# A change to a kernel

A Trainium2 kernel in Tile. Each change is traced through the code before it is run; then its result is given, and at the end why.

## The inputs

From the reference program:

~~~python
D_MODEL = 1024
BATCH = 1
SEQ = 1024
DEPTH = 2
HEAD_DIM = 64
NORM_EPS = 1e-6
A_HEADS = 8
A_WIDTH = A_HEADS * HEAD_DIM
LORA_W = 64
LORA_A = 64
LNX_EPS = 64e-5
B_GROUPS = 8
B_GROUP_DIM = 64
B_WIDTH = B_GROUPS * B_GROUP_DIM
CHUNK = 128
GMLP_LN_EPS = 1e-5
EVEN_MIX = A_WIDTH + B_WIDTH
SHIFT_W = 3 * A_WIDTH + LORA_W + LORA_A
EVEN_IN = SHIFT_W + 2 * B_WIDTH + EVEN_MIX
C_HEADS = 16
C_KV_HEADS = 2
C_GROUP = C_HEADS // C_KV_HEADS
WINDOW = 128
ODD_MIX = C_HEADS * HEAD_DIM
KV_W = C_KV_HEADS * HEAD_DIM
ODD_IN = ODD_MIX + 2 * KV_W + ODD_MIX
N_EVEN = (DEPTH + 1) // 2
N_ODD = DEPTH // 2
kernel_name = "hybrid_rwkv7_gmlp_swa_adaln"
_drawn_inputs = setup_inputs
def setup_inputs(seed: int = 0) -> dict:
    key = jax.random.key(seed)
    ks = jax.random.split(key, 32)
    f32 = jnp.float32
    nrm = lambda k, shape, s: (jax.random.normal(k, shape, f32) * s).astype(f32)
    D = D_MODEL
    return {
        "x": nrm(ks[0], (BATCH, SEQ, D), 1.0),
        "c": nrm(ks[1], (BATCH, D), 1.0),
        "ada_w": nrm(ks[2], (DEPTH, D, 3 * D), 0.2 * D ** -0.5),
        "ada_b": nrm(ks[3], (DEPTH, 3 * D), 0.1),
        "norm_g": 1.0 + nrm(ks[4], (DEPTH, D), 0.02),
        "e_w_in": nrm(ks[5], (N_EVEN, D, EVEN_IN), D ** -0.5),
        "e_mu": jax.random.uniform(ks[6], (N_EVEN, SHIFT_W), f32),
        "e_w0": -0.5 + nrm(ks[7], (N_EVEN, A_WIDTH), 0.5),
        "e_w_up": nrm(ks[8], (N_EVEN, LORA_W, A_WIDTH), 0.5 * LORA_W ** -0.5),
        "e_a0": nrm(ks[9], (N_EVEN, A_WIDTH), 0.5),
        "e_a_up": nrm(ks[10], (N_EVEN, LORA_A, A_WIDTH), 0.5 * LORA_A ** -0.5),
        "e_k_k": 0.85 + nrm(ks[11], (N_EVEN, A_WIDTH), 0.05),
        "e_k_a": 1.0 + nrm(ks[12], (N_EVEN, A_WIDTH), 0.05),
        "e_r_k": nrm(ks[13], (N_EVEN, A_HEADS, HEAD_DIM), 0.1),
        "e_lnx_g": 1.0 + nrm(ks[14], (N_EVEN, A_WIDTH), 0.02),
        "e_lnx_b": nrm(ks[15], (N_EVEN, A_WIDTH), 0.02),
        "e_sg_ln_g": 1.0 + nrm(ks[16], (N_EVEN, B_WIDTH), 0.02),
        "e_sg_ln_b": nrm(ks[17], (N_EVEN, B_WIDTH), 0.02),
        "e_sg_w": nrm(ks[18], (N_EVEN, B_GROUPS, CHUNK, CHUNK), CHUNK ** -0.5),
        "e_sg_b": 1.0 + nrm(ks[19], (N_EVEN, B_GROUPS, CHUNK), 0.02),
        "e_w_out": nrm(ks[20], (N_EVEN, EVEN_MIX, D), EVEN_MIX ** -0.5),
        "o_w_in": nrm(ks[21], (N_ODD, D, ODD_IN), D ** -0.5),
        "o_sinks": nrm(ks[22], (N_ODD, C_HEADS), 0.5),
        "o_w_out": nrm(ks[23], (N_ODD, ODD_MIX, D), ODD_MIX ** -0.5),
        "final_g": 1.0 + nrm(ks[24], (D,), 0.02),
    }
def setup_inputs(seed=0):
    import zlib
    import numpy as np
    out = dict(_drawn_inputs(seed))
    spreads = {}
    factors = {'norm_g': 8.0,
     'e_w0': 28.672,
     'e_w_up': 64.0,
     'e_a0': 3.509,
     'e_a_up': 3.916,
     'e_k_k': 64.0,
     'e_k_a': 8.0,
     'e_r_k': 3.348,
     'e_lnx_g': 64.0,
     'e_lnx_b': 181.674,
     'e_sg_ln_g': 64.0,
     'e_sg_ln_b': 64.0,
     'e_sg_b': 64.0,
     'o_sinks': 200.0,
     'final_g': 22.121,
     'e_sg_w': 3.733,
     'o_w_in': 8.0,
     'o_w_out': 8.0}
    for name, (base, spread) in spreads.items():
        noise = np.random.default_rng([zlib.crc32(name.encode()), seed]).standard_normal(out[name].shape)
        drawn = base * np.exp(spread * noise) if base else spread * noise
        out[name] = __import__('jax').numpy.asarray(drawn.astype(out[name].dtype))
    for name, factor in factors.items():
        out[name] = (out[name] * factor).astype(out[name].dtype)
    return out
~~~

## The kernel

This version passes the check below. Parts that the changes do not touch are left out, as marked.

~~~python
import math
from contextlib import ExitStack
import numpy as np
import concourse.bacc as _bacc
import concourse.bass as bass
import concourse.tile as tile
from concourse import mybir
from concourse._compat import with_exitstack
F32 = mybir.dt.float32
F32R = mybir.dt.float32r
BF16 = mybir.dt.bfloat16
AF = mybir.ActivationFunctionType
# ... lines 13 to 16 left out
P = 128
# ... lines 18 to 39 left out
for _name, _w in (
    ("ident", 128), ("cblk", 128), ("oblk", 128), ("sel", 2), ("mr", 64), ("ma", 64),
    ("lt16", 128), ("m01", 2), ("bm", 2), ("tri", 128), ("alibi", 256),
# ... lines 43 to 49 left out
LAT = {"debt": 0.7, "share": 0.4, "p1": 2.31, "uw": 3.0, "mq": 4.0, "f0": 0.5, "sv0": 4.0, "wo": 2.31, "x1": 6.0, "yf": 7.85, "fetch": 3.85, "unit_norm": 12.0, "c81": 4.0, "qt1": 1.5, "bkt": 1.0, "qt2": 20.0, "qt3": 1.65, "qt4": 1.77, "qt5": 1.2, "qt6": 1.0, "yn": 12.0, "gm_tail1": 1.0, "gm_tail2": 12.0, "lnb": 1.0, "do_ada1": 5.25, "pick1": 0.5, "hop": 1.3, "ada": 8.0}
def _consts():
    c = np.zeros((P, NCON), np.float32)
    def put(name, a):
        c[:, CONSTS[name]:CONSTS[name] + a.shape[1]] = a
# ... lines 55 to 69 left out
    put("m01", np.stack([lane == 0, lane == 1], 1))
# ... lines 71 to 79 left out
def tile_kernel(ctx, tc, x, cons, par, rows, ada, ada0, ew, wup, sgw, sgb, ewo, ow, owo, out, dbg=None):
# ... lines 81 to 90 left out
    def cost(lhsT, rhs):
        n = math.prod(rhs.shape[1:])
        m = math.prod(lhsT.shape[1:])
# ... lines 94 to 99 left out
    def transpose(out, in_, ident):
        clock[0] += 512 / 2400.0
        return nc.tensor.transpose(out, in_, ident)
    V = nc.vector
# ... lines 104 to 106 left out
    wp = ctx.enter_context(tc.tile_pool(name="wp", bufs=2))
# ... lines 108 to 110 left out
    ps = pes.enter_context(tc.tile_pool(name="ps", bufs=2, space=PSUM, reuse_waits="tile"))
# ... lines 112 to 114 left out
        return ps.tile([P, HT], F32, name=name, tag="m", bufs=2)
    def pg(name):
        return ps.tile([P, HT], F32, name=name, tag="g", bufs=1)
    def psc(name):
        return ps.tile([P, HT], F32, name=name, tag="sc", bufs=1)
    def pM():
        return ps.tile([P, HT], F32, name="pM", tag="M", bufs=1)
# ... lines 122 to 137 left out
    V.tensor_scalar(out=ommu, in0=prm[:, COLS["mu"]:COLS["mu"] + 13], scalar1=-1.0, scalar2=1.0, op0=ALU.mult, op1=ALU.add)
    w0h = der[:, 13:17]
    V.tensor_scalar(out=w0h, in0=prm[:, COLS["w0"]:COLS["w0"] + 4], scalar1=0.5, scalar2=None, op0=ALU.mult)
    a0h = der[:, 17:21]
    V.tensor_scalar(out=a0h, in0=prm[:, COLS["a0"]:COLS["a0"] + 4], scalar1=0.5, scalar2=None, op0=ALU.mult)
    kah = der[:, 21:25]
    V.tensor_scalar(out=kah, in0=prm[:, COLS["ka"]:COLS["ka"] + 4], scalar1=0.5, scalar2=None, op0=ALU.mult)
    omka = der[:, 25:29]
    V.tensor_scalar(out=omka, in0=kah, scalar1=-1.0, scalar2=1.0, op0=ALU.mult, op1=ALU.add)
    rkh = der[:, 29:33]
    V.tensor_scalar(out=rkh, in0=prm[:, COLS["rk"]:COLS["rk"] + 4], scalar1=0.5, scalar2=None, op0=ALU.mult)
    lgh = der[:, 33:37]
    V.tensor_scalar(out=lgh, in0=prm[:, COLS["lg"]:COLS["lg"] + 4], scalar1=0.5, scalar2=None, op0=ALU.mult)
    lbh = der[:, 37:41]
    V.tensor_scalar(out=lbh, in0=prm[:, COLS["lb"]:COLS["lb"] + 4], scalar1=0.5, scalar2=None, op0=ALU.mult)
# ... lines 153 to 155 left out
    V.scalar_tensor_tensor(out=cth, in0=cth, scalar=1.0, in1=prm[:, 0:8], op0=ALU.add, op1=ALU.mult)
    V.tensor_scalar(out=cond, in0=cth, scalar1=0.5, scalar2=None, op0=ALU.mult)
# ... lines 158 to 166 left out
        V.tensor_tensor(out=dst, in0=pt[:, 0:nn], in1=prm[:, base:base + nn], op=ALU.add)
# ... lines 168 to 174 left out
        V.tensor_tensor(out=st[:, 2:3], in0=st[:, 0:1], in1=st[:, 1:2], op=ALU.add)
        V.tensor_scalar(out=st[:, 2:3], in0=st[:, 2:3], scalar1=1.0 / D, scalar2=NORM_EPS, op0=ALU.mult, op1=ALU.add)
        G.tensor_tensor(out=st[:, 3:4], in0=st[:, 2:3], in1=nhalf[:, 0:1], op=ALU.pow)
        return st[:, 3:4]
    def h_block(layer, xn, h, c0, pool, pf, bufs, tag):
        hi, lo = h[c0 // HT]
        sl = slice(c0 % HT, c0 % HT + P)
        for g in range(2):
            gs = slice(g * 4, g * 4 + 4)
# ... lines 184 to 194 left out
        raws = [wp.tile([P, 4, P], F32, name="wraw", tag="wraw", bufs=3) for g in range(2)]
# ... lines 196 to 200 left out
    def wsplit(raws, pace=True, E=G):
        hi = wp.tile([P, KC, P], F32R, name="whi", tag="whi", bufs=2)
        lo = wp.tile([P, KC, P], F32R, name="wlo", tag="wlo", bufs=2)
        for g in range(2):
            gs = slice(g * 4, g * 4 + 4)
# ... lines 206 to 241 left out
    BOOST = 1000000
# ... lines 243 to 253 left out
        V.scalar_tensor_tensor(out=dst[:, 1:HT], in0=pt[:, 0:HT - 1], scalar=PC("mu", n), in1=dst[:, 1:HT], op0=ALU.mult, op1=ALU.add)
# ... lines 255 to 259 left out
    def lora_evac(half, pt):
        sl = slice(half * HT, (half + 1) * HT)
# ... lines 262 to 275 left out
    with tc.tile_pool(name="st0", bufs=1, side="right", reuse_waits="tile") as sp, tc.manual_schedule(engines={nc.tensor.engine}):
# ... lines 277 to 295 left out
        def wpiece(i, g):
            gs = slice(g * 4, g * 4 + 4)
# ... lines 298 to 301 left out
        def ada_first(q):
# ... lines 303 to 317 left out
            ks2 = slice(2 * q, 2 * q + 2)
# ... lines 319 to 341 left out
        pts = [pproj("p0"), pproj("p1"), pM(), ps.tile([P, HT], F32, name="py", tag="y", bufs=1)]
# ... lines 343 to 392 left out
    gl = gls.enter_context(tc.tile_pool(name="gl", bufs=1, reuse_waits="tile"))
    res = ExitStack()
    u0 = res.enter_context(tc.tile_pool(name="u0", bufs=1, side="right", reuse_waits="tile"))
    rsol = res.enter_context(tc.tile_pool(name="rsol", bufs=1, side="right", reuse_waits="tile"))
    rcon = rsol.tile([P, NC1 - NC0], F32, name="rcon")
# ... lines 398 to 400 left out
    Z = rsol.tile([P, 8, P], F32, name="Z")
# ... lines 402 to 405 left out
    rows2 = (slice(0, 64), slice(64, 128))
    def utile(u, shape, name):
        return (u1 if u % 2 else u0).tile(shape, F32, name=name, tag=name, bufs=1)
    def tmp(nm, tag="t", bufs=5):
        return (lp if tag == "tp" else rt).tile([P, HT], F32, name=nm, tag=tag, bufs=bufs)
    def norm_scale(pt, sq, scale, eps, op0, op1, nm, pool):
        S.activation(sq, pt, AF.Square)
        st = pool.tile([P, 8], F32, name="ns" + nm, tag="ns" + nm, bufs=2)
        V.tensor_reduce(out=st, in_=sq.rearrange("p (a b) -> p a b", b=64), axis=AX.X, op=ALU.add)
        V.tensor_scalar(out=st, in0=st, scalar1=scale, scalar2=eps, op0=op0, op1=op1)
        iv = pool.tile([P, 8], F32, name="ni" + nm, tag="ni" + nm, bufs=2)
        G.tensor_tensor(out=iv, in0=st, in1=nhalf[:, 0:8], op=ALU.pow)
        V.tensor_tensor(out=sq.rearrange("p (a b) -> p a b", b=64), in0=pt.rearrange("p (a b) -> p a b", b=64), in1=iv.unsqueeze(2).to_broadcast([P, 8, 64]), op=ALU.mult)
    def front(un):
        j, half = un // 2, un % 2
        kS, rS, vS = ks.pop(un)
        ls = slice(half * HT, (half + 1) * HT)
        cj = slice(j * P, (j + 1) * P)
# ... lines 424 to 440 left out
        V.tensor_tensor(out=f, in0=kS, in1=f, op=ALU.mult)
# ... lines 442 to 447 left out
            transpose(pt[:, b * P:(b + 1) * P], kkn[:, b * P:(b + 1) * P], ident)
        sq = tmp("sqk")
        norm_scale(pt, sq, 1e-24, None, ALU.max, ALU.bypass, "k", rt)
        yield LAT["unit_norm"]
        pb = pm("kb")
        for b in range(4):
            transpose(pb[:, b * P:(b + 1) * P], sq[:, b * P:(b + 1) * P], ident)
        S.activation(kkn, pb, AF.Copy)
        kk8 = c8(kkn)
        f8 = c8(f)
        e28 = c8(E2)
        BK = rsol.tile([P, 8, P], F32, name="BK", tag="BK", bufs=1)
        V.tensor_tensor(out=BK[0:64, :, 64:128], in0=f8[0:64], in1=e28[0:64], op=ALU.mult)
        V.tensor_tensor(out=BK[64:128, :, 0:64], in0=f8[64:128], in1=e28[64:128], op=ALU.mult)
        V.scalar_tensor_tensor(out=tha, in0=tha, scalar=1.0, in1=E2, op0=ALU.add, op1=ALU.mult)
        aE8 = c8(tha)
        V.scalar_tensor_tensor(out=BK[0:64, :, 0:64], in0=kk8[0:64], scalar=0.5, in1=aE8[0:64], op0=ALU.mult, op1=ALU.mult)
        V.scalar_tensor_tensor(out=BK[64:128, :, 64:128], in0=kk8[64:128], scalar=0.5, in1=aE8[64:128], op0=ALU.mult, op1=ALU.mult)
        qb = tmp("qb")
        S.activation(qb, rS, AF.Copy, scale=rkh[:, j:j + 1])
        G.tensor_tensor(out=qb, in0=qb, in1=f, op=ALU.mult)
        qh = [rt.tile([P, HT], F32R, name="qh", tag="t", bufs=5) for n in range(2)]
        S.activation(qh[0], qb, AF.Copy)
        G.tensor_tensor(out=qh[1], in0=qb, in1=qh[0].bitcast(F32), op=ALU.subtract)
        pre[0] = un + 1
        yield lambda: scanned[0] >= un - 1
        AR = utile(un, [P, 2, 8, 64], "AR")
        e18 = c8(E1)
        V.scalar_tensor_tensor(out=AR[:, 0, :, 1:64], in0=kk8[:, :, 1:64], scalar=-1.0, in1=e18[:, :, 0:63], op0=ALU.mult, op1=ALU.mult)
        V.tensor_scalar(out=AR[:, 0, :, 0:1], in0=kk8[:, :, 0:1], scalar1=-1.0, scalar2=None, op0=ALU.mult)
        G.tensor_tensor(out=AR[:, 1, :, :], in0=c8(rS), in1=e18, op=ALU.mult)
        dC = lp.tile([P, 8], F32, name="dC", tag="dC", bufs=3)
        G.tensor_copy(dC.unsqueeze(2), e18[:, :, 63:64])
        us[un] = dict(AR=AR, BK=BK, dC=dC)
        solvable[0] = un + 1
        yield LAT["f0"]
        SV = utile(un, [P, 8, 2, 64], "SV")
        pv = pm("vn")
        for q in range(4):
            mm(pv[:, q * P:(q + 1) * P], lhsT=vS[:, q * P:(q + 1) * P], rhs=cblk, start=True, stop=True)
        pv4 = pv.rearrange("p (q e v) -> p q e v", q=4, e=2)
        S.activation(SV[64:128, 0:8:2, 0, :], pv4[0:64, :, 0, :], AF.Copy)
        S.activation(SV[64:128, 1:8:2, 0, :], pv4[64:128, :, 0, :], AF.Copy)
        S.activation(SV[0:64, 0:8:2, 1, :], pv4[0:64, :, 1, :], AF.Copy)
        S.activation(SV[0:64, 1:8:2, 1, :], pv4[64:128, :, 1, :], AF.Copy)
        yield LAT["c81"]
        BR = utile(un, [P, 8, 2, 2, 64], "BR")
        for g in range(2):
            pt = pm("bkt")
            for i in range(4):
                transpose(pt[:, i * P:(i + 1) * P], BK[:, g * 4 + i, :], ident)
            yield LAT["bkt"]
            S.activation(BR[:, g * 4:g * 4 + 4, :, 0, :], pt.rearrange("p (c e k) -> p c e k", c=4, e=2), AF.Copy)
        PA = utile(un, [P, 8, 2, 64], "PA")
        pt = pm("an")
        for i in range(4):
            transpose(pt[:, i * P:(i + 1) * P], AR[:, 0, 2 * i:2 * i + 2, :], ident)
        p4 = pt.rearrange("p (i e k) -> p i e k", i=4, e=2)
        for e in range(2):
            for cp in range(2):
                S.activation(PA[rows2[e], cp:8:2, 1, :], p4[rows2[cp], :, e, :], AF.Copy)
        us[un].update(SV=SV, BR=BR, PA=PA)
        scannable[0] = un + 1
        pq = pm("bon")
        for n in range(2):
            mm(pq, lhsT=oblr, rhs=qh[n], start=n == 0, stop=n == 1)
        yield lambda: posted[0] >= un - 1
        bv = lp.tile([P, HT], F32, name="bv", tag="bv", bufs=2)
        V.tensor_tensor(out=bv, in0=pq, in1=vS, op=ALU.mult)
        us[un].update(bv=bv)
    def solve(un):
        AR, BK = us[un]["AR"], us[un].pop("BK")
        yield LAT["sv0"]
# ... lines 521 to 531 stand in the diff
            cg = slice(g * 4, g * 4 + 4)
            pts = [pm("A"), pM()]
            for i in range(4):
                c = g * 4 + i
                for hd in range(2):
                    hs = rows2[hd]
                    mm(pts[hd][:, i * P:(i + 1) * P], lhsT=BK[hs, c, :], rhs=AR[hs, :, c, :], start=True, stop=True)
            for hd in range(2):
                os = rows2[1 - hd]
                p4 = pts[hd].rearrange("p (c t) -> p c t", t=P)
                V.tensor_tensor(out=BR[:, cg, hd, 1, :], in0=p4[:, :, 64:128], in1=mr4, op=ALU.mult)
                V.tensor_tensor(out=AV[os, cg, :], in0=p4[os, :, 0:64], in1=ma4[os], op=ALU.mult)
                b0 = hd * 64
                for qd in range(2):
                    rows = slice(b0 + qd * 32, b0 + qd * 32 + 32)
                    ac = qd * 32
                    S.activation(Dgv[rows, cg, :, :], p4[rows, :, ac:ac + 32].rearrange("p c (b t) -> p c b t", b=2), AF.Copy)
# ... lines 549 to 562 stand in the diff
            nc_ = i // 2 + 1
# ... lines 564 to 575 stand in the diff
        pt = pm("p1")
        for c in range(8):
            for e in range(2):
                mm(pt[rows2[e], c * 64:c * 64 + 64], lhsT=AV[rows2[1 - e], c, :], rhs=SV[rows2[1 - e], c, e, :], start=True, stop=True, tile_position=(64 - e * 64, e * 64))
        S.activation(PA[:, :, 0, :], pt.rearrange("p (c v) -> p c v", c=8), AF.Copy)
        yield LAT["qt2"]
        p1 = pM()
        p2 = p1[:, 256:384].rearrange("p (c t) -> p c t", t=16)
        for c in range(8):
# ... lines 585 to 599 stand in the diff
            rs = slice(qd * 32, qd * 32 + 32)
            zc = qd * 32
            if qd % 2:
                V.tensor_copy(Z[rs, :, zc:zc + 32], Zq[rs])
            else:
                S.activation(Z[rs, :, zc:zc + 32], Zq[rs], AF.Copy)
        yield LAT["qt4"]
        p1 = pM()
        p1v = p1.rearrange("p (c t) -> p c t", t=64)
        for c in range(8):
# ... lines 610 to 616 stand in the diff
        for c in range(8):
            for hd in range(2):
                a, b = hd * 64, hd * 64 + 32
                mm(p1v[a:a + 32, c, 32:64], lhsT=M1[b:b + 32, c, :], rhs=Zq[b:b + 32, c, :], start=True, stop=True, tile_position=(b, a))
        S.activation(Z[0:32, :, 32:64], p1v[0:32, :, 32:64], AF.Copy)
        S.activation(Z[64:96, :, 96:128], p1v[64:96, :, 32:64], AF.Copy)
        yield LAT["qt6"]
    def prep(un):
        u = us[un]
        AR, SV, BR, PA, dC = (u[k] for k in ("AR", "SV", "BR", "PA", "dC"))
        for g in range(2):
            cg = slice(g * 4, g * 4 + 4)
            pt = pm("uw")
            for i in range(4):
                mm(pt[:, i * P:(i + 1) * P], lhsT=Z[:, g * 4 + i, :], rhs=PA[:, g * 4 + i, :, :], start=True, stop=True)
            p4 = pt.rearrange("p (c a v) -> p c a v", c=4, a=2)
            S.activation(PA[:, cg, 1, :], p4[:, :, 1, :], AF.Copy)
            S.activation(SV[0:64, cg, 0, :], p4[0:64, :, 0, :], AF.Copy)
            S.activation(SV[64:128, cg, 1, :], p4[64:128, :, 0, :], AF.Copy)
        wdone[0] = un + 1
        yield LAT["uw"]
        for g in range(2):
            cg = slice(g * 4, g * 4 + 4)
            pt = pm("mq")
            for i in range(4):
                for e, hs in enumerate(rows2):
                    mm(pt[hs, i * P:(i + 1) * P], lhsT=PA[hs, g * 4 + i, 1, :], rhs=BR[hs, g * 4 + i, e, :, :], start=True, stop=True)
            p4 = pt.rearrange("p (c a v) -> p c a v", c=4, a=2)
            V.tensor_tensor(out=AR[:, 0, cg, :], in0=p4[:, :, 0, :], in1=i2.unsqueeze(1).to_broadcast([P, 4, 64]), op=ALU.add)
            V.tensor_tensor(out=AR[:, 1, cg, :], in0=p4[:, :, 1, :], in1=AR[:, 1, cg, :], op=ALU.add)
        pn = pm("pn")
        for c in range(8):
            for e, hs in enumerate(rows2):
                mm(pn[hs, c * 64:c * 64 + 64], lhsT=BR[:, c, e, 0, :], rhs=SV[:, c, e, :], start=True, stop=True)
        V.tensor_tensor(out=PA[:, :, 0, :], in0=pn.rearrange("p (c v) -> p c v", c=8), in1=dC.unsqueeze(2).to_broadcast([P, 8, 64]), op=ALU.mult)
        yield LAT["mq"]
    def scan(un):
        half, u = un % 2, us[un]
        AR, SV, BR, PA, dC = (u[k] for k in ("AR", "SV", "BR", "PA", "dC"))
        if half:
            V.tensor_copy(PA[:, 0, 1, :], Sst)
        else:
            V.tensor_copy(PA[:, 1, 1, :], PA[:, 0, 0, :])
        yield LAT["hop"]
        pc = psc("chain")
        for c in range(1 - half, 8 - half):
            yc = slice(c * 64, c * 64 + 64)
            for hs in rows2:
                mm(pc[hs, yc], lhsT=AR[hs, 0, c, :], rhs=PA[hs, c, 1, :], start=True, stop=True)
            V.scalar_tensor_tensor(out=PA[:, c + 1, 1, :] if c < 7 else Sst, in0=pc[:, yc], scalar=dC[:, c:c + 1], in1=PA[:, c, 0, :], op0=ALU.mult, op1=ALU.add)
            if c == 4:
                py = ps.tile([P, HT], F32, name="py", tag="y", bufs=1)
                for i in range(8):
                    for e, hs in enumerate(rows2):
                        mm(py[hs, i * 64:i * 64 + 64], lhsT=BR[:, i, e, 1, :], rhs=SV[:, i, e, :], start=i == 0, stop=False)
            if c < 7:
                yield LAT["hop"]
        for c in range(1 - half, 8):
            for hs in rows2:
                mm(py[hs, c * 64:c * 64 + 64], lhsT=AR[hs, 1, c, :], rhs=PA[hs, c, 1, :], start=False, stop=c == 7)
        return py
    def post(un, py):
        j, bv = un // 2, us[un]["bv"]
        sq = tmp("sqy", "tp", 2)
        norm_scale(py, sq, 1.0 / 64, LNX_EPS, ALU.mult, ALU.add, "y", lp)
        yield LAT["yn"]
        pb = pm("yt")
        for b in range(4):
            transpose(pb[:, b * P:(b + 1) * P], sq[:, b * P:(b + 1) * P], ident)
        yc = tmp("yc", "tp", 2)
        y4 = yc.rearrange("p (b c t) -> p b c t", b=4, c=2)
        p4 = pb.rearrange("p (b e t) -> p b e t", b=4, e=2)
        for e in range(2):
            for cp in range(2):
                S.activation(y4[rows2[e], :, cp, :], p4[rows2[cp], :, e, :], AF.Copy)
        V.scalar_tensor_tensor(out=bv, in0=yc, scalar=lgh[:, j:j + 1], in1=bv, op0=ALU.mult, op1=ALU.add)
    def silu2(pt, th):
        S.activation(th, pt, AF.Tanh, scale=0.5)
        V.scalar_tensor_tensor(out=th, in0=th, scalar=1.0, in1=pt, op0=ALU.add, op1=ALU.mult)
    tri = gl.tile([P, P], F32, name="tri")
    nc.scalar.dma_start(out=tri, in_=cons[:, NC1:NC2])
    def ghalf(nm, tag, bufs):
        return gl.tile([P, HT], F32, name=nm, tag=tag, bufs=bufs)
    def gm_consts(j):
        sgwt = gl.tile([P, 2, P], F32, name="sgwt", tag="sgwt", bufs=1)
        nc.scalar.dma_start(out=sgwt, in_=sgw[:, 2 * j:2 * j + 2, :])
        lnb = gl.tile([P, P], F32, name="lnb", tag="lnb", bufs=1)
        nc.scalar.dma_start(out=lnb, in_=rows[3, j * P:(j + 1) * P].partition_broadcast(P))
        bst = gl.tile([P, P], F32, name="bst", tag="bst", bufs=1)
        for g in range(2):
            nc.scalar.dma_start(out=bst[g * 64:g * 64 + 64, :], in_=sgb[2 * j + g, :].partition_broadcast(64))
        return sgwt, lnb, bst
    def gm_tail(j, half, vT):
        sgwt, lnb, bst = gmc[j]
        yield LAT["gm_tail1"]
        if half == 0:
            paced(G.tensor_tensor(out=sgwt, in0=sgwt, in1=tri.unsqueeze(1).to_broadcast([P, 2, P]), op=ALU.mult))
        vn = gl.tile([P, 4, 2, 64], F32, name="vn", tag="vn", bufs=1)
        pv = pg("gvn")
        for i in range(4):
            mm(pv[:, i * P:(i + 1) * P], lhsT=vT[:, i * P:(i + 1) * P], rhs=cblk, start=True, stop=True)
        sq = ghalf("gsq", "gt", 3)
        S.activation(sq, pv, AF.Square)
        st = gl.tile([P, 8], F32, name="gst", tag="gst", bufs=2)
        V.tensor_reduce(out=st, in_=sq.rearrange("p (a d) -> p a d", d=64), axis=AX.X, op=ALU.add)
        V.tensor_scalar(out=st, in0=st, scalar1=1.0 / 64, scalar2=GMLP_EPS, op0=ALU.mult, op1=ALU.add)
        rs = gl.tile([P, 8], F32, name="grs", tag="grs", bufs=2)
        G.tensor_tensor(out=rs, in0=st, in1=nhalf[:, 0:8], op=ALU.pow)
        vg = vn.rearrange("p b g d -> p (b g) d")
        V.tensor_tensor(out=vg, in0=pv.rearrange("p (a d) -> p a d", d=64), in1=rs.unsqueeze(2).to_broadcast([P, 8, 64]), op=ALU.mult)
        yield LAT["gm_tail2"]
        yield lambda: (j, half) in gated_u
        if half == 0:
            pb = pg("lnb")
            for g in range(2):
                mm(pb[g * 64:g * 64 + 64, 0:P], lhsT=lnb[:, g * 64:g * 64 + 64], rhs=sgwt[:, g, :], start=True, stop=True)
            V.tensor_tensor(out=bst, in0=pb[:, 0:P], in1=bst, op=ALU.add)
            yield LAT["lnb"]
        ut = gated_u.pop((j, half))
        px = pg("mix")
        for i in range(4):
            for g in range(2):
                mm(px[g * 64:g * 64 + 64, i * P:(i + 1) * P], lhsT=vn[:, i, g, :], rhs=sgwt[:, g, :], start=True, stop=True)
        mx = ghalf("mx", "gt", 3)
        V.scalar_tensor_tensor(out=mx.rearrange("p (b t) -> p b t", t=P), in0=px.rearrange("p (b t) -> p b t", t=P), scalar=PC("sg", j), in1=bst.unsqueeze(1).to_broadcast([P, 4, P]), op0=ALU.mult, op1=ALU.add)
        V.tensor_tensor(out=ut, in0=mx, in1=ut, op=ALU.mult)
        nc.sync.dma_start(out=y0d[:, 4 + j, half * HT:(half + 1) * HT], in_=ut)
    def do_ada(layer, part):
        for n in range(2):
            acc = ghalf("adacc", "gt", 3)
            c0 = part * D + n * HT
            for k in range(KC):
                raw = gl.tile([P, HT], F32, name="araw", tag="araw", bufs=1)
                nc.sync.dma_start(out=raw, in_=ada[layer, k * P:(k + 1) * P, c0:c0 + HT])
                yield LAT["do_ada1"]
                if k:
                    op = V.scalar_tensor_tensor(out=acc, in0=raw, scalar=cond[:, k:k + 1], in1=acc, op0=ALU.mult, op1=ALU.add)
                else:
                    op = V.tensor_scalar(out=acc, in0=raw, scalar1=cond[:, 0:1], scalar2=None, op0=ALU.mult)
                paced(op)
            yield LAT["ada"]
            if part < 2:
                ada_cols(layer, acc, part, n * 4, 4, pg)
            else:
                pt = pg("adag")
                mm(pt[0:1, :], lhsT=ones[:, 0:1], rhs=acc, start=True, stop=True)
                S.activation(acc[0:1, :], pt[0:1, :], AF.Copy)
# ... lines 764 to 770 stand in the diff
            silu2(pt, gz)
            gzs[2 * j + half] = gz
        return f
    def u_evac(j):
        def f(half, pt):
            uts[j, half] = ghalf("uT", "uT", 2)
            S.activation(uts[j, half], pt, AF.Copy, scale=0.5)
        return f
    def zg_evac(j):
        def f(half, pt):
            gz = ghalf("ggz", "gt", 3)
            silu2(pt, gz)
            ut = uts.pop((j, half))
            G.tensor_tensor(out=ut, in0=gz, in1=ut, op=ALU.mult)
            gated_u[j, half] = ut
        return f
    tailq = []
    def v_evac(j):
        def f(half, pt):
            vT = ghalf("vT", "gt", 3)
            S.activation(vT, pt, AF.Copy)
            tailq.append(gm_tail(j, half, vT))
        return f
    jobs = []
    for j in range(4):
        def zok(j=j):
            return posted[0] >= 2 * j and fronts[0] >= min(j + 1, ZF)
        jobs.append((21 + j, z_evac(j), zok))
    for j in range(4):
        def ok(j=j):
            return fronts[0] >= 2 * j - 1
        for n in (4 + j, j, 8 + j) if j else ():
            jobs.append((n, krv_evac(n, j), ok))
    for j in range(4):
        def gok(j=j):
            return tails[0] >= 2 * j and fronts[0] >= min(j + 1, 3)
        for n, e in ((17 + j, v_evac(j)), (13 + j, u_evac(j)), (25 + j, zg_evac(j))):
            jobs.append((n, e, gok))
    def stream():
        def pick():
            for i, job in enumerate(jobs):
                if job[2]():
                    jobs.pop(i)
                    if 17 <= job[0] < 21:
                        gmc[job[0] - 17] = gm_consts(job[0] - 17)
                    return job[1], wfetch(ew[job[0]]), job[0]
            return None
        for i in range(4):
            if i == 1:
                cur = pick()
            pt = yield from gproj(ws[i], 1)
            FIRST[i][1](1, pt)
            if i == 1:
                w = wsplit(cur[1])
        while cur:
            nxt = pick()
            pt = yield from gproj(w, 0)
            cur[0](0, pt)
            if nxt:
                wn = wsplit(nxt[1])
            pt = yield from gproj(w, 1)
            if cur[2] < 12:
                yield lambda: (solvable, pre, fronts)[cur[2] // 4][0] >= 2 * (cur[2] % 4)
            cur[0](1, pt)
            while jobs and nxt is None:
                nxt = pick()
                if nxt is None:
                    yield LAT["pick1"]
                else:
                    yield LAT["fetch"]
                    wn = wsplit(nxt[1])
            cur = nxt
            if cur:
                w = wn
        done["h1"] = new_h()
    def prioritised(gen, offset):
        val = None
        while True:
            with tc.high_priority(offset=offset):
                try:
                    val = next(gen)
                except StopIteration:
                    return
            yield val
    def fronts_thread():
        for un in range(8):
            yield lambda: len(ks.get(un, ())) == 3 and solving[0] >= un
            yield from prioritised(front(un), BOOST)
            fronts[0] = un + 1
    def solve_thread():
# ... lines 861 to 866 stand in the diff
        scanned[0] = un + 1
        threads.append([1, post_gen(un, py), clock[0], None])
    def post_gen(un, py):
        yield from prioritised(post(un, py), BOOST)
        yield lambda: un in gzs
        j, half = un // 2, un % 2
        gz = gzs.pop(un)
        V.scalar_tensor_tensor(out=gz, in0=us.pop(un)["bv"], scalar=lbh[:, j:j + 1], in1=gz, op0=ALU.add, op1=ALU.mult)
        nc.sync.dma_start(out=y0d[:, j, half * HT:(half + 1) * HT], in_=gz)
        posted[0] = un + 1
    def prep_thread():
        for un in range(8):
            yield lambda: solved[0] > un
            yield from prioritised(prep(un), BOOST)
            prepped[0] = un + 1
    def scan_thread():
        for un in range(8):
            yield lambda: prepped[0] > un
            yield from prioritised(scan_gen(un), 2 * BOOST)
    def tail_thread():
        while tails[0] < 8:
            yield lambda: bool(tailq)
            yield from tailq.pop(0)
            tails[0] += 1
    def ada_thread():
        yield lambda: fronts[0] >= 1
        for layer, part in ((1, 0), (1, 1), (0, 2), (1, 2)):
            yield from do_ada(layer, part)
        done["ada"] = True
    x1d = dp.tile([T, D], F32, name="x1d")
    done = {}
    stored = [0]
    def wo0_thread():
        wo = done["wo0"] = []
        pool = None
        def alloc(i):
            if i < 6:
                return [rt.tile([P, HT], F32R, name="wo", tag="krv" if i < 3 else "t", bufs=6 if i < 3 else 5) for n in range(2)] if i < 5 else \
                    [rt.tile([P, HT], F32R, name="wo", tag=t, bufs=b) for t, b in (("t", 5), ("wupt", 1))]
            if i == 6:
                t = rt.tile([P, 2, HT], F32R, name="wo", tag="lora")
                return [t[:, 0, :], t[:, 1, :]]
            return [pool.tile([P, HT], F32R, name="wo", tag="wo", bufs=18) for n in range(2)]
        yield lambda: fronts[0] == 8
        for i in range(16):
            if i == 7:
                yield lambda: wdone[0] == 8 and scanned[0] >= 7
                res.close()
                pool = wes.enter_context(tc.tile_pool(name="woB", bufs=1, side="right", reuse_waits="tile"))
            raw = wp.tile([P, HT], F32, name="woraw", tag="wraw", bufs=3)
            nc.sync.dma_start(out=raw, in_=ewo[i // 2 * P:(i // 2 + 1) * P, i % 2 * HT:(i % 2 + 1) * HT])
            yield LAT["wo"]
            hi, lo = alloc(i)
            wo.append((hi, lo))
            a = S.activation(hi, raw, AF.Copy)
            b = (V if i % 2 else G).tensor_tensor(out=lo, in0=raw, in1=hi.bitcast(F32), op=ALU.subtract)
            paced(a, b)
        done["wo"] = True
    def x1_tail(b, x1):
        for n in range(2):
            nc.sync.dma_start(out=x1d[b * P:(b + 1) * P, n * HT:(n + 1) * HT], in_=x1[n])
        r = rms_scale(x1, gl, pg)
        for n in range(2):
            V.tensor_scalar(out=x1[n], in0=x1[n], scalar1=r, scalar2=None, op0=ALU.mult)
        yield LAT["x1"]
        h_block(1, x1, done["h1"], b * P, gl, pm, 3, "gt")
        stored[0] += 1
    def out0_thread():
        yield lambda: "h1" in done and "wo" in done and "ada" in done and posted[0] >= 7 and tails[0] >= 7
        gate = []
        for n in range(2):
            ns = slice(n * HT, (n + 1) * HT)
            g, b = gl.tile([P, HT], F32, name="gate", tag="uT", bufs=2), gl.tile([P, HT], F32, name="gateb", tag="gt", bufs=3)
            nc.scalar.dma_start(out=g, in_=gated[0, ns].partition_broadcast(P))
            nc.scalar.dma_start(out=b, in_=rows[0, ns].partition_broadcast(P))
            V.tensor_tensor(out=g, in0=g, in1=b, op=ALU.add)
            gate.append(g)
        wo = done["wo0"]
        def fetch(b):
            raws = [wp.tile([P, 4, P], F32, name="wraw", tag="wraw", bufs=3) for g in range(2)]
            for g in range(2):
                nc.sync.dma_start(out=raws[g], in_=y0d[:, g * 4:g * 4 + 4, b * P:(b + 1) * P])
            return raws
        nxt = fetch(0)
        yield LAT["yf"]
        for b in range(NB):
            if nxt is None:
                yield lambda: posted[0] == 8 and tails[0] == 8
                nxt = fetch(b)
                yield LAT["yf"]
            yh, yl = wsplit(nxt, True, V)
            nxt = None
            if b + 1 < NB and (b + 1 < 4 or posted[0] == 8 and tails[0] == 8):
                nxt = fetch(b + 1)
            yield lambda: stored[0] >= b - 1
            xt = [lp.tile([P, HT], F32, name="xr", tag=t, bufs=2) for t in ("bv", "gz")]
            for n in range(2):
                nc.scalar.dma_start(out=xt[n], in_=x[b * P:(b + 1) * P, n * HT:(n + 1) * HT])
            for n in range(2):
                ns = slice(n * HT, (n + 1) * HT)
                pt = pproj("op")
                for k in range(KC):
                    for m, (u, w) in enumerate(((yh, 0), (yh, 1), (yl, 0))):
                        mm(pt, lhsT=u[:, k, :], rhs=wo[2 * k + n][w], start=(k == 0 and m == 0), stop=(k == KC - 1 and m == 2))
                        yield 0.0
                V.tensor_tensor(out=pt, in0=pt, in1=gate[n], op=ALU.mult)
                V.tensor_tensor(out=xt[n], in0=pt, in1=xt[n], op=ALU.add)
            threads.append([3, x1_tail(b, xt), clock[0], None])
            if b == NB - 2:
                raws = wfetch(ow[8])
        done["w8"] = wsplit(raws)
        raws = wfetch(ow[9])
        yield lambda: stored[0] >= 4
        done["k0"] = yield from gproj(done["w8"], 0, done["h1"])
# ... lines 981 to 987 stand in the diff
        while threads:
            threads.sort(key=lambda t: t[0])
            live = []
            for t in threads:
                if t[3] is not None and t[3]():
                    t[3], t[2] = None, clock[0]
                if t[3] is None:
                    live.append(t)
            assert live, "no thread can go on"
            ready = [t for t in live if t[2] <= clock[0] + 1e-9]
            go = next((t for t in ready if t[0] >= 6), None) if debt > LAT["debt"] else None
            go = go or (ready[0] if ready else None)
            if go is None:
                go = min(live, key=lambda t: t[2])
                debt = max(0.0, debt - (go[2] - clock[0]))
                clock[0] = go[2]
            t0 = clock[0]
            try:
                v = next(go[1])
            except StopIteration:
                threads.remove(go)
                continue
            debt = max(0.0, debt + (clock[0] - t0) * (LAT["share"] if go[0] < 6 else -1.0))
            if callable(v):
                go[3] = v
            else:
                go[2] = clock[0] + v
    with tc.manual_schedule(engines={nc.tensor.engine}):
        drive()
    wes.close()
    rfs.close()
    gls.close()
    les.close()
    pes.close()
    if "x1" in dbg:
        nc.sync.dma_start(out=dbg["x1"], in_=x1d)
    h = done["h1"]
    ps = ctx.enter_context(tc.tile_pool(name="ps1", bufs=2, space=PSUM, reuse_waits="tile"))
    def p1(tag):
        return ps.tile([P, HT], F32, name="p" + tag, tag=tag, bufs=2)
    ypl = ctx.enter_context(tc.tile_pool(name="ypl", bufs=1, side="right", reuse_waits="tile"))
    y = ypl.tile([P, KC, T], F32, name="y1")
    at = ctx.enter_context(tc.tile_pool(name="at", bufs=1, side="right", reuse_waits="tile"))
    nsink = at.tile([P, 16], F32, name="nsink")
    nc.scalar.dma_start(out=nsink, in_=rows[4, 0:16].partition_broadcast(P))
    V.tensor_scalar(out=nsink, in0=nsink, scalar1=-1.0, scalar2=None, op0=ALU.mult)
    alibi = at.tile([P, 2 * P], F32, name="alibi")
    nc.scalar.dma_start(out=alibi, in_=cons[:, NC2:NCON])
    KH = [at.tile([P, T], F32R, name=f"KH{g}") for g in range(2)]
    KL = [at.tile([P, T], F32R, name=f"KL{g}") for g in range(2)]
    for half in range(2):
        sl = slice(half * HT, (half + 1) * HT)
        pt = proj(done["w8"], h, half) if half else done["k0"]
        for g in range(2):
            a = slice(g * 64, g * 64 + 64)
            o = slice(64 - g * 64, 128 - g * 64)
            S.activation(KH[g][a, sl], pt[a, :], AF.Copy)
            V.tensor_tensor(out=KL[g][a, sl], in0=pt[a, :], in1=KH[g][a, sl].bitcast(F32), op=ALU.subtract)
            V.tensor_copy(KH[g][o, sl], KH[g][a, sl].bitcast(F32))
            V.tensor_copy(KL[g][o, sl], KL[g][a, sl].bitcast(F32))
    VV = at.tile([P, NB, 2, 2, 64], F32R, name="VV")
    for half in range(2):
        vt = at.tile([P, HT], F32, name="vt", tag="zth", bufs=2)
        S.activation(vt, proj(done["w9"], h, half) if half else done["v0"], AF.Copy)
        pt = p1("T")
        for i in range(4):
            transpose(pt[:, i * P:(i + 1) * P], vt[:, i * P:(i + 1) * P], ident)
        p5 = pt.rearrange("p (b g d) -> p b g d", b=4, g=2)
        vb = slice(half * 4, half * 4 + 4)
        for g in range(2):
            S.activation(VV[:, vb, g, 0, :], p5[:, :, g, :], AF.Copy)
            V.tensor_tensor(out=VV[:, vb, g, 1, :], in0=p5[:, :, g, :], in1=VV[:, vb, g, 0, :].bitcast(F32), op=ALU.subtract)
    N1 = 4
    def attend(n, half, Q, bias):
        g = n // 4
        for i2 in range(2):
            po = ps.tile([P, 2, 2, P], F32, name="po", tag="O", bufs=2)
            for i1 in range(2):
# ... lines 1066 to 1070 left out
                pS3 = p1("S").rearrange("p (e k) -> p e k", e=2)
                Sx = at.tile([P, 2, 2 * P + 2], F32, name="Sx", tag="Sx", bufs=5)
                nm = at.tile([P, 2], F32, name="nm", tag="nm", bufs=4)
                sm = at.tile([P, 2], F32, name="sm", tag="sm", bufs=4)
                G.tensor_copy(Sx[:, :, 2 * P:2 * P + 1], nsink[:, 2 * n:2 * n + 2].unsqueeze(2))
# ... lines 1076 to 1078 left out
                for e in range(2):
                    hd = 2 * n + e
                    V.tensor_tensor_reduce(out=Sx[:, e, off:2 * P], in0=pS3[:, e, 0:nk], in1=bias[e][:, off:], scale=1.0,
                                           scalar=nsink[:, hd:hd + 1], op0=ALU.add, op1=ALU.min, accum_out=nm[:, e:e + 1])
                pr = Sx
                for e in range(2):
                    S.activation(pr[:, e, off:2 * P + 1], Sx[:, e, off:2 * P + 1], AF.Exp, bias=nm[:, e:e + 1], scale=-1.0, accum_out=sm[:, e:e + 1])
# ... lines 1086 to 1090 left out
                pT = p1("T")
# ... lines 1092 to 1098 left out
                ks = slice(2 - nkb, 2)
# ... lines 1100 to 1107 left out
            ysl = slice(half * HT + i2 * 2 * P, half * HT + (i2 + 1) * 2 * P)
# ... lines 1109 to 1115 left out
    def zgate(n, w, half):
        sl = slice(half * HT, (half + 1) * HT)
# ... lines 1118 to 1120 left out
        V.scalar_tensor_tensor(out=y[:, n, sl], in0=th, scalar=1.0, in1=pt, op0=ALU.add, op1=ALU.mult)
    def qproj(n, w, half):
        pt = proj(w, h, half)
        Q = []
        for e in range(2):
            a = slice(e * 64, e * 64 + 64)
            o = slice(64 - e * 64, 128 - e * 64)
# ... lines 1128 to 1153 left out
    for n in range(KC):
        bias = biases(n)
        for half in range(2 if n < N1 else 1):
            with tc.high_priority(offset=BOOST):
# ... lines 1158 to 1164 left out
            raw = wp.tile([P, HT], F32, name="wraw", tag="wraw", bufs=3)
# ... lines 1166 to 1169 left out
    for n in range(N1, KC):
        with tc.high_priority(offset=BOOST):
# ... lines 1172 to 1175 left out
    def half_tiles(name, tag, bufs, src, dt=F32):
        ts = [at.tile([P, HT], dt, name=name, tag=tag, bufs=bufs) for n in range(2)]
        for n in range(2):
            nc.scalar.dma_start(out=ts[n], in_=src(slice(n * HT, (n + 1) * HT)))
# ... lines 1180 to 1183 left out
        V.tensor_tensor(out=gate[n], in0=gate[n], in1=gb[n], op=ALU.add)
    fg = half_tiles("fg", "zth", 2, lambda ns: rows[2, ns].partition_broadcast(P))
    for b in range(NB):
        sl = slice(b * P, (b + 1) * P)
# ... lines 1188 to 1190 left out
        V.tensor_tensor(out=yl, in0=y[:, :, sl], in1=yh.bitcast(F32), op=ALU.subtract)
# ... lines 1192 to 1209 left out
        V.tensor_scalar(out=st[:, 0:1], in0=st[:, 0:1], scalar1=1.0 / D, scalar2=NORM_EPS, op0=ALU.mult, op1=ALU.add)
# ... lines 1211 to 1221 left out
def _layout(i):
# ... lines 1223 to 1234 left out
    def tiles(w):
        n = w.shape[1] // P
# ... lines 1237 to 1252 left out
def kernel(**inputs):
    from concourse.bass_utils import run_bass_kernel_spmd as _run
    arrays = _layout(inputs)
    nc = _bacc.Bacc("TRN2", target_bir_lowering=False, num_devices=1)
    args = {
        k: nc.dram_tensor(k, a.shape, mybir.dt.from_np(a.dtype), kind="ExternalInput").ap()
# ... lines 1259 to 1265 left out
~~~

## The check

Each version is built for the chip and then run in the instruction-level simulator with its race detector on. The run must end, and the outputs must be finite and agree with the reference within bounds. A version can fail by a data race, a semaphore race, a deadlock, NaN or inf, wrong values, a read of memory that it has not written, or a refusal by the build. The simulator fills memory that was never written with NaN and refuses most reads of bytes that still belong to an earlier tile. Tile gives a tile its slot at its first write; tiles of one tag take their slots in the order in which the code first writes them, while other ready work may be reordered; a deadlock over slots is found when the kernel is built.

## Change 1, to the kernel above

~~~diff
--- before.py
+++ after.py
@@ -521,11 +521,11 @@
         yield lambda: scannable[0] > un
         SV, BR, PA = (us[un][k] for k in ("SV", "BR", "PA"))
         AV = rsol.tile([P, 8, 64], F32, name="AV", tag="AV", bufs=1)
-        def qt(nm, shape=(16, 16)):
-            return rsol.tile([P, *shape], F32, name=nm, tag="q", bufs=5)
-        Dg = qt("Dg")
+        def qt(nm, tag, shape=(16, 16), bufs=1):
+            return rsol.tile([P, *shape], F32, name=nm, tag=tag, bufs=bufs)
+        Dg = qt("Dg", "Dg")
         Dgv = Dg.rearrange("p (b c) t -> p c b t", b=2)
-        N21 = rsol.tile([P, 8, 32], F32, name="N21", tag="N21", bufs=1)
+        N21 = rsol.tile([P, 8, 32], F32, name="N21", tag="N21", bufs=2)
         mr4 = RC("mr", 64).unsqueeze(1).to_broadcast([P, 4, 64])
         ma4 = RC("ma", 64).unsqueeze(1).to_broadcast([P, 4, 64])
         for g in range(2):
@@ -549,14 +549,15 @@
                 S.activation(N21[b0:b0 + 32, cg, :], p4[b0:b0 + 32, :, 32:64], AF.Copy)
             yield LAT["qt1"]
         solving[0] = un + 1
-        LN = rsol.tile([P, 16, 32], F32, name="LN", tag="LN", bufs=1)
-        V.transpose(LN, Dg.rearrange("p x t -> p t x").unsqueeze(2).to_broadcast([P, 16, 2, 16]))
         LT = rsol.tile([P, 16, 8], F32, name="LT", tag="LT", bufs=1)
         S.activation(LT.rearrange("p a b -> p (a b)"), RC("lt16", 128), AF.Copy)
         m01 = RC("m01", 2)
-        Lf = qt("Lf")
-        V.tensor_scalar(out=Lf, in0=LN[:, :, 0:16], scalar1=m01[:, 0:1], scalar2=None, op0=ALU.mult)
-        V.scalar_tensor_tensor(out=Lf, in0=LN[:, :, 16:32], scalar=m01[:, 1:2], in1=Lf, op0=ALU.mult, op1=ALU.add)
+        Lf = qt("Lf", "Lf")
+        for x in (slice(0, 8), slice(8, 16)):
+            LN = qt("LN", "LN", (8, 32))
+            V.transpose(LN, Dg[:, :, x].rearrange("p x t -> p t x").unsqueeze(2).to_broadcast([P, 8, 2, 16]))
+            V.tensor_scalar(out=Lf[:, x, :], in0=LN[:, :, 0:16], scalar1=m01[:, 0:1], scalar2=None, op0=ALU.mult)
+            V.scalar_tensor_tensor(out=Lf[:, x, :], in0=LN[:, :, 16:32], scalar=m01[:, 1:2], in1=Lf[:, x, :], op0=ALU.mult, op1=ALU.add)
         V.memset(Lf.rearrange("p a b -> p (a b)")[:, 0:256:17], 1.0)
         LTt = LT.rearrange("p i c -> p c i")
         for i in range(1, 16):
@@ -564,12 +565,12 @@
             pr = rsol.tile([P, 8, 16], F32, name="pr", tag="pr", bufs=1)
             V.tensor_tensor(out=pr[:, 0:nc_, 0:i + 1], in0=Lf[:, i:i + 1, 0:i + 1].to_broadcast([P, nc_, i + 1]), in1=LTt[:, 0:nc_, 0:i + 1], op=ALU.mult)
             V.tensor_reduce(out=LT[:, i, 0:nc_], in_=pr[:, 0:nc_, 0:i + 1], axis=AX.X, op=ALU.add)
-        Tm = qt("Tm")
+        Tm = qt("Tm", "LN")
         V.transpose(Tm.rearrange("p x (k r) -> p k r x", r=2), LTt.unsqueeze(2).to_broadcast([P, 8, 2, 16]))
-        ZT = qt("ZT", (8, 32))
+        ZT = qt("ZT", "Z3", (8, 32), 3)
         V.tensor_tensor(out=ZT.rearrange("p c (b t) -> p b c t", b=2), in0=Tm.rearrange("p (b c) t -> p b c t", b=2),
                         in1=RC("bm", 2).unsqueeze(2).unsqueeze(3).to_broadcast([P, 2, 8, 16]), op=ALU.mult)
-        Zq = qt("Zq", (8, 32))
+        Zq = qt("Zq", "Z3", (8, 32), 3)
         V.transpose(Zq, ZT)
         Df = Dg.rearrange("p x t -> p (x t)")
         yield LAT["p1"]
@@ -585,15 +586,20 @@
             for qd in range(4):
                 a = qd * 32
                 mm(p1[a:a + 32, c * 32:c * 32 + 32], lhsT=Df[a:a + 16, 112 + c * 16:144 + c * 16], rhs=ZT[a:a + 16, c, :], start=True, stop=True, tile_position=(a, a))
-        M0 = qt("M0", (8, 32))
+        M0 = qt("M0", "Z3", (8, 32), 3)
         S.activation(M0, p1[:, 0:256].rearrange("p (c t) -> p c t", t=32), AF.Copy)
+        us[un].update(N21=N21, Zq=Zq, M0=M0, p2=p2)
+    def invert(un):
+        N21, Zq, M0, p2 = (us[un].pop(k) for k in ("N21", "Zq", "M0", "p2"))
+        def qt(nm, tag, shape=(16, 16), bufs=1):
+            return rsol.tile([P, *shape], F32, name=nm, tag=tag, bufs=bufs)
         yield LAT["qt3"]
         for c in range(8):
             for qd in range(4):
                 a = qd * 32
                 mm(p2[a:a + 32, c, :], lhsT=M0[a:a + 32, c, :], rhs=Zq[a:a + 32, c, 16:32], start=True, stop=True, tile_position=(a, a))
         V.tensor_tensor(out=Zq[:, :, 16:32], in0=Zq[:, :, 16:32], in1=p2, op=ALU.add)
-        Tq = qt("Tq", (8, 32))
+        Tq = qt("Tq", "Z3", (8, 32), 3)
         V.transpose(Tq, Zq)
         yield lambda: wdone[0] >= un
         for qd in range(4):
@@ -610,7 +616,7 @@
             for hd in range(2):
                 a, b = hd * 64, hd * 64 + 32
                 mm(p1v[b:b + 32, c, 0:32], lhsT=N21[a:a + 32, c, :], rhs=Tq[a:a + 32, c, :], start=True, stop=True, tile_position=(a, b))
-        M1 = qt("M1", (8, 32))
+        M1 = N21
         S.activation(M1[32:64], p1v[32:64, :, 0:32], AF.Copy)
         S.activation(M1[96:128], p1v[96:128, :, 0:32], AF.Copy)
         yield LAT["qt5"]
@@ -764,7 +770,7 @@
                 nc.sync.dma_start(out=gated[layer:layer + 1, n * HT:(n + 1) * HT], in_=acc[0:1, :])
     us, gzs, uts, gated_u, gmc = {}, {}, {}, {}, {}
     solving, solved, fronts, posted, tails, scanned = [0], [0], [0], [0], [0], [0]
-    solvable, pre, scannable, wdone, prepped = [0], [0], [0], [0], [0]
+    halved, solvable, pre, scannable, wdone, prepped = [0], [0], [0], [0], [0], [0]
     def z_evac(j):
         def f(half, pt):
             gz = lp.tile([P, HT], F32, name="gz", tag="gz", bufs=2)
@@ -861,6 +867,11 @@
         for un in range(8):
             yield lambda: solvable[0] > un
             yield from prioritised(solve(un), BOOST)
+            halved[0] = un + 1
+    def invert_thread():
+        for un in range(8):
+            yield lambda: halved[0] > un
+            yield from prioritised(invert(un), BOOST)
             solved[0] = un + 1
     def scan_gen(un):
         py = yield from scan(un)
@@ -981,7 +992,7 @@
         done["w9"] = wsplit(raws)
         done["v0"] = yield from gproj(done["w9"], 0, done["h1"])
     wes = ExitStack()
-    threads = [[0, scan_thread(), 0.0, None], [1, prep_thread(), 0.0, None], [1, solve_thread(), 0.0, None], [2, fronts_thread(), 0.0, None],
+    threads = [[0, scan_thread(), 0.0, None], [1, prep_thread(), 0.0, None], [1, invert_thread(), 0.0, None], [1, solve_thread(), 0.0, None], [2, fronts_thread(), 0.0, None],
                [4, tail_thread(), 0.0, None], [5, ada_thread(), 0.0, None], [6, stream(), 0.0, None], [5, wo0_thread(), 0.0, None], [7, out0_thread(), 0.0, None]]
     def drive():
         clock[0] = debt = 0.0
~~~

### Trace

1. The hunks, in order.
- 521: `qt` takes its own tag and `bufs` instead of tag "q" with 5 slots. `Dg` gets tag "Dg" (1 slot). `N21` goes from 1 slot to 2.
- 549: `LN` [P,16,32] becomes two [P,8,32] tiles of tag "LN" (1 slot), one per slice `x`. `Lf` gets tag "Lf".
- 564: `Tm` joins tag "LN". `ZT` and `Zq` use tag "Z3" (3 slots).
- 585: `M0` uses "Z3". `solve` ends after `M0`. The rest becomes `invert`, which receives `N21, Zq, M0, p2`. `p2` is a view of PSUM tile `p1`, tag "M", 1 slot. `Tq` uses "Z3".
- 610: `M1` is now the tile `N21`.
- 764, 861, 981: counter `halved`, new `invert_thread`, listed at priority 1 before `solve_thread`.

2. SBUF per partition. Before: q 5×1024 + LN 2048 + N21 1024 = 8192 B. After: Dg 1024 + Lf 1024 + LN 1024 + Z3 3072 + N21 2048 = 8192 B. No growth.

3. Is the split transpose the same computation? `Dg` is [p, x, t]. `Dg[:, :, x]` slices the last axis, and `"p x t -> p t x"` puts it first. The input is [P, 8, 2, 16], 256 elements, equal to `LN` [P, 8, 32]. Each index of the sliced axis forms one 32×32 block, so slice 0:8 gives old rows `LN[:, 0:8]` and slice 8:16 gives old rows 8:16. Each pass writes `Lf[:, x, :]` with `tensor_scalar` before `scalar_tensor_tensor` reads it. All 16 rows are written before the memset. The values are unchanged.

4. Tag "LN", one slot: LN#0, LN#1, `Tm`, all written and read by V in code order. LN#0's two readers precede LN#1's write. `Tm` reads `LTt` only. Its reader, the `ZT` multiply, precedes the next unit's LN#0. No cycle forms.

5. `M1 = N21`. `N21` is written on rows `b0:b0+32`, that is 0:32 and 64:96, and read as `N21[a:a + 32]` with a = 0, 64. `M1` is written on 32:64 and 96:128 and read as `M1[b:b + 32]` with b = 32, 96. The rows are disjoint and each is written before its read. With 2 slots, `N21` of unit un+1 does not wait on unit un.

6. What now gates `solve(un+1)`? Before, it started only after the whole of `solve(un)`, inversion included. Now `solve_thread` waits on `solvable[0] > un` and `solve` waits on `scannable[0] > un`. Neither tests `solved`. `front(un+1)` needs `solving[0] >= un+1`, which is set before the substitution loop of `solve(un)`, and `scanned[0] >= un`. So `solve(un+1)` may be traced while `invert(un)` is open, provided scan(un−1) has finished.

7. Tag "M" has one slot. `solve(un)` allocates `p1 = pM()` and writes columns 0:256. `invert(un)` writes `p2 = p1[:, 256:384]` only after `yield LAT["qt3"]` (1.65). `solve(un+1)` allocates `pts = [pm("A"), pM()]`. If those matmuls are traced before the `p2` matmuls, they need the slot that `p1` still holds. PE runs under `tc.manual_schedule(engines={nc.tensor.engine})`, and the Trainium skill, "PSUM — Partial Sum Buffer", states that matmuls start and finish in program order. The `pts[1]` matmul would wait for the release of `p1`, which needs the `p2` matmuls queued behind it. That is a cycle.

8. Can that order occur? When `solve(un)` returns, the same `next` sets `halved`, hands over the `solvable` lambda, and `invert` starts with a 1.65 sleep. If `solvable[0] > un+1`, solve passes `yield LAT["sv0"]` with 4.0, so it resumes 4.0 later. `invert` is ready at 1.65 and stands before solve at equal priority, and the sort is stable. The `p2` matmuls therefore come first. This suspicion closes on `"sv0": 4.0` against `"qt3": 1.65`.

9. The second "M" tile of `invert`. After `Tq` comes `yield lambda: wdone[0] >= un`, then `qt4` (1.77), then `p1 = pM()` with the first matmul group and the `M1` copies. After `yield LAT["qt5"]` (1.2) the second group writes `p1v[a:a+32, c, 32:64]`. A `pM()` of `solve(un+1)` traced inside that 1.2 window gives the cycle of step 7.
- Take the end of `solve(un)` as time 0, with prep(un−1) already done.
- `invert` wakes at 1.65 and issues 32 small matmuls, costing d on `clock`.
- It wakes again at about 3.42 + d, issues 16 matmuls costing d′, and sleeps until about 4.62 + d + d′.
- `solve(un+1)` wakes at 4.0 for g = 0. After `qt1` (1.5) it takes another `pM()` for g = 1 at about 5.5 plus the cost of 8 matmuls.
- If 3.42 + d < 4.0, the g = 0 allocation falls inside the window.
- If d is larger, g = 0 goes first, and g = 1 at about 5.5 or later competes with a window ending near 4.62 + d + d′.
The body of `cost` is left out, so d cannot be formed. A transpose costs 512/2400 = 0.21, and 32 matmuls of 16 columns at a floor near 25 ns cost about 0.8. The two timelines overlap on either reading.

10. Is `solve(un+1)` ready at time 0? It needs `scannable[0] > un+1`, which needs `scanned[0] >= un`. `solve(un)` lasts `sv0` + 2×`qt1` + `p1` + `qt2` ≈ 29 from its start. After `invert(un−1)`, which takes about 6, prep takes 3 + 4 and scan takes about 8×1.3 ≈ 10, which totals about 23. So scan(un−1) can end within `solve(un)`. `front(un+1)` also needs `unit_norm` 12, then 0.5 + 4 + 2 after the scan gate, which brings `scannable` to about 30. That lands at or shortly after the end of `solve(un)`, which is the span of `invert(un)`. For un = 0 the gate `scanned[0] >= 0` is open, but `front(0)` first has to finish, and the K, R, V job for un = 1 must have arrived. Seven unit pairs each give two allocations a chance at the window.

11. Tag "Z3", three slots: ZT0, Zq0, M0_0, then Tq0 takes ZT0's slot, whose readers are finished. ZT1 comes in the V stream right after the second `qt1` of `solve(un+1)`, at about 7 or later. M0_0 is freed by the `p2` matmuls, so ZT1 has a slot. Zq1 needs Zq0 or Tq0 released by the matmul groups of `invert`. If `invert` is held at `wdone`, those groups can be traced later, and the second of them needs `M1`. The V work of `invert` can be reordered around the blocked `Zq1` write, but `pm("p1")` does not depend on Zq1, so no certain cycle shows here.

12. `Z` is written only after `wdone[0] >= un` and read by prep after `solved`. `PA[:, :, 0, :]` is still written in `solve`, before `halved`. Both orders hold.

13. Values, space and first writes hold in steps 2 to 5 and 12. The remaining risk is the single "M" slot, held by `invert` across `yield LAT["qt5"]` while nothing keeps the `pM()` of `solve(un+1)` out, with PE order fixed. Steps 9 and 10 put that allocation in the same time span for several units. The exact clock rests on unprinted lines, so the collision is likely rather than certain. The forecast is a slot deadlock, found when the kernel is built.

Verdict before the run: it deadlocks (chance of passing: 35 in 100).

### Result

The version deadlocked.

~~~text
DeadlockException: Deadlock detected!
Tile sgwt_4403 (needed by I-4404, InstDMACopy from kernel.py::708) is waiting for a slot of tag 'sgwt' (without tag= or offset=, a tile's tag is its name) of pool 'gl' (bufs=1); all of that tag's slots are held by sgwt_1608.
Tile lnb_4405 (needed by I-4406, InstDMACopy from kernel.py::710) is waiting for a slot of tag 'lnb' (without tag= or offset=, a tile's tag is its name) of pool 'gl' (bufs=1); all of that tag's slots are held by lnb_1610.
Tile bst_4407 (needed by I-4408, InstDMACopy from kernel.py::713) is waiting for a slot of tag 'bst' (without tag= or offset=, a tile's tag is its name) of pool 'gl' (bufs=1); all of that tag's slots are held by bst_1612.
Tile LT_2232 (needed by I-2233, InstActivation from kernel.py::553) is waiting for a slot of tag 'LT' (without tag= or offset=, a tile's tag is its name) of pool 'rsol' (bufs=1); all of that tag's slots are held by LT_1409.
Tile wraw_1616 (needed by I-1618, InstDMACopy from kernel.py::197) is waiting for a slot of tag 'wraw' (without tag= or offset=, a tile's tag is its name) of pool 'wp' (bufs=3); all of that tag's slots are held by wraw_1311, wraw_1312, wraw_1615.
Tile araw_1406 (needed by I-1407, InstDMACopy from kernel.py::756) is waiting for a slot of tag 'araw' (without tag= or offset=, a tile's tag is its name) of pool 'gl' (bufs=1); all of that tag's slots are held by araw_1302.
Tile pM_1365 (needed by I-1367, InstMatmult from kernel.py::99) is waiting for a slot of tag 'M' of pool 'ps' (bufs=1); all of that tag's slots are held by pM_1341.
If the tiles on a line above must be live at the same time, raise bufs= for their tag or give some of them another tag.
  line 1273, in kernel: with tile.TileContext(nc, schedule_with_timeline_sim=True) as tc:
~~~

## Trying a fix

Step 9 found this. `pM_1341` fits the `pM()` of `invert(0)`, kept open over `yield LAT["qt5"]`; `pM_1365`, first written by I-1367 one matmul after the "A" tile's, fits `pts` of `solve(1)`. No tag "M" hold may cross a yield, so `p2` also needs its own tile.

~~~diff
--- before.py
+++ after.py
@@ -582,5 +582,4 @@
         yield LAT["qt2"]
         p1 = pM()
-        p2 = p1[:, 256:384].rearrange("p (c t) -> p c t", t=16)
         for c in range(8):
             for qd in range(4):
@@ -589,10 +588,11 @@
         M0 = qt("M0", "Z3", (8, 32), 3)
         S.activation(M0, p1[:, 0:256].rearrange("p (c t) -> p c t", t=32), AF.Copy)
-        us[un].update(N21=N21, Zq=Zq, M0=M0, p2=p2)
+        us[un].update(N21=N21, Zq=Zq, M0=M0)
     def invert(un):
-        N21, Zq, M0, p2 = (us[un].pop(k) for k in ("N21", "Zq", "M0", "p2"))
+        N21, Zq, M0 = (us[un].pop(k) for k in ("N21", "Zq", "M0"))
         def qt(nm, tag, shape=(16, 16), bufs=1):
             return rsol.tile([P, *shape], F32, name=nm, tag=tag, bufs=bufs)
         yield LAT["qt3"]
+        p2 = pM()[:, 0:P].rearrange("p (c t) -> p c t", t=16)
         for c in range(8):
             for qd in range(4):
@@ -621,4 +621,5 @@
         S.activation(M1[96:128], p1v[96:128, :, 0:32], AF.Copy)
         yield LAT["qt5"]
+        p1v = pM().rearrange("p (c t) -> p c t", t=64)
         for c in range(8):
             for hd in range(2):
~~~

Every tag "M" tile is now filled and has its readers traced before the next yield, so an interleaved `pM()` of the other thread only waits for matmuls already queued. PSUM stays at one "M" slot. The remaining risk is tag "Z3": its three slots suffice only while `invert(un)` is traced well before the `M0` of `solve(un+1)`. The `scanned` gate and about 29 against 6 in delays favour that, so a pass is expected. Chance of passing: 80 in 100.

The patched version passed the check.

The pass confirms the two fresh tiles together; neither was run alone, nor was the version run on a chip. The patch cures the fault for the check and keeps the overlap. "No tag "M" hold may cross a yield" is too strict: a hold across a yield does harm only where its release waits for TensorE work traced after that yield. "Every" includes a `pM()` whose uses are left out, and "only waits for matmuls already queued" omits the tile's readers on the Vector and Scalar engines. No printed line shows another place to mend.

## Why change 1 failed

The rule comes from the code: tag "M" has `bufs=1`, a slot is released only after all accessors of its tile, and `tc.manual_schedule(engines={nc.tensor.engine})` fixes TensorE to traced order. So no `pM()` write may be traced between two matmul groups on an earlier "M" tile. Before the change both groups lay inside `solve`, and one thread kept the next unit's `pts = [pm("A"), pM()]` behind them.

On a chip. The build stops while the instructions are being ordered, so no program exists and nothing reaches a chip.

The trace in hindsight. Step 9 decided it, with the cycle set out in step 7. The sums recount: 3.42, 4.62 and 5.5 in step 9, and 8192 B both ways in step 2. Step 9's d rested on the left-out body of `cost`, its 0.8 was a guess, so its "overlap on either reading" was not shown, and step 10's timeline was an estimate; the message fits an overlap at `qt5`. Step 8's closing of the `p2` span is not confirmed, since the patched version changes both spans. Step 11's "Z3" doubt: the tag is absent from the message, and the patched version keeps its 3 slots.

To carry over. When one traced thread is split into two that interleave under a fixed TensorE order, list every tile whose release waits for TensorE work traced after a yield, and check whether the other thread can, in that gap, run out of slots of the same tag and queue TensorE work that needs the new tile.
